# A change to a kernel

A Trainium2 kernel in Tile. Each change is traced through the code before it is run; then its result is given, and at the end why.

## The inputs

From the reference program:

~~~python
D_MODEL = 1024
BATCH = 1
SEQ = 1024
DEPTH = 1
PLE_DIM = 256
D_FF = 2816
HG_HEADS = 8
HG_DK = 128
HG_DV = 128
HG_WIDTH = HG_HEADS * HG_DK
HG_VWIDTH = HG_HEADS * HG_DV
CHUNK = 64
POOL_WINDOWS = (2, 4, 8, 16)
POOL_GROUPS = 4
POOL_CH = 128
POOL_WIDTH = POOL_GROUPS * POOL_CH
IN_SIZES = (HG_WIDTH, HG_WIDTH, HG_VWIDTH, HG_VWIDTH, POOL_WIDTH, D_MODEL, D_MODEL)
IN_COLS = HG_WIDTH * 2 + HG_VWIDTH * 2 + POOL_WIDTH + 2 * D_MODEL
EPS = 1e-6
kernel_name = "hybrid_hgrn2_pool_macaron_block"
_drawn_inputs = setup_inputs
def setup_inputs(seed: int = 0) -> dict:
    key = jax.random.key(seed)
    ks = jax.random.split(key, 26)
    L = DEPTH
    return {
        "x": jax.random.normal(ks[0], (BATCH, SEQ, D_MODEL), jnp.float32),
        "p": jax.random.normal(ks[1], (DEPTH, BATCH, SEQ, PLE_DIM), jnp.float32),
        "ffn1_norm": _gain(ks[2], (L, D_MODEL)),
        "ffn1_w1": _normal(ks[3], (L, D_MODEL, D_FF), D_MODEL),
        "ffn1_w3": _normal(ks[4], (L, D_MODEL, D_FF), D_MODEL),
        "ffn1_w2": _normal(ks[5], (L, D_FF, D_MODEL), D_FF),
        "mix_norm": _gain(ks[6], (L, D_MODEL)),
        "w_in": _normal(ks[7], (L, D_MODEL, IN_COLS), D_MODEL),
        "hgrn_lb": 0.1 * jax.random.normal(ks[8], (L + 1, HG_WIDTH), jnp.float32),
        "hgrn_onorm": _gain(ks[9], (L, HG_VWIDTH)),
        "w_branch_a": _normal(ks[10], (L, HG_VWIDTH, D_MODEL), HG_VWIDTH),
        "pool_w": _normal(ks[11], (L, POOL_GROUPS, POOL_CH, POOL_CH), POOL_CH),
        "pool_scale": _gain(ks[12], (L, POOL_WIDTH)),
        "w_branch_b": _normal(ks[13], (L, POOL_WIDTH, D_MODEL), POOL_WIDTH),
        "w_out": _normal(ks[14], (L, D_MODEL, D_MODEL), D_MODEL),
        "ffn2_norm": _gain(ks[15], (L, D_MODEL)),
        "ffn2_w1": _normal(ks[16], (L, D_MODEL, D_FF), D_MODEL),
        "ffn2_w3": _normal(ks[17], (L, D_MODEL, D_FF), D_MODEL),
        "ffn2_w2": _normal(ks[18], (L, D_FF, D_MODEL), D_FF),
        "ple_norm": _gain(ks[19], (L, D_MODEL)),
        "ple_w_gate": _normal(ks[20], (L, D_MODEL, D_MODEL), D_MODEL),
        "ple_w_proj": _normal(ks[21], (L, PLE_DIM, D_MODEL), PLE_DIM),
        "ple_post_norm": _gain(ks[22], (L, D_MODEL)),
        "final_norm": _gain(ks[23], (D_MODEL,)),
    }
def setup_inputs(seed=0):
    import zlib
    import numpy as np
    out = dict(_drawn_inputs(seed))
    spreads = {}
    factors = {'ffn1_norm': 6.679,
     'mix_norm': 4.826,
     'hgrn_lb': 8.0,
     'hgrn_onorm': 99.517,
     'pool_scale': 79.926,
     'ffn2_norm': 27.494,
     'ple_norm': 200.0,
     'ple_post_norm': 200.0,
     'final_norm': 24.628}
    for name, (base, spread) in spreads.items():
        noise = np.random.default_rng([zlib.crc32(name.encode()), seed]).standard_normal(out[name].shape)
        drawn = base * np.exp(spread * noise) if base else spread * noise
        out[name] = __import__('jax').numpy.asarray(drawn.astype(out[name].dtype))
    for name, factor in factors.items():
        out[name] = (out[name] * factor).astype(out[name].dtype)
    return out
~~~

## The kernel

This version passes the check below. Parts that the changes do not touch are left out, as marked.

~~~python
from contextlib import ExitStack
import concourse.bass as bass
import concourse.tile as tile
from concourse import mybir
from concourse._compat import with_exitstack
from concourse.masks import make_identity
F32 = mybir.dt.float32
F32R = mybir.dt.float32r
BF16 = mybir.dt.bfloat16
U32 = mybir.dt.uint32
U16 = mybir.dt.uint16
AF = mybir.ActivationFunctionType
ALU = mybir.AluOpType
P = 128
T = 1024
D = 1024
NT = T // P
KC = D // P
FC = 22
FP = FC // 2
HEADS = 8
NG = 4
HALF = 512
EPS = 1e-6
LEVELS = (1, 2, 4, 8, 16, 32, 64)
WARM = 34
ROOM = {"a": (1024, 28), "w": (1024, 12), "q": (1024, 4), "u": (512, 8), "h": (512, 5)}
BANKS = {"pA": 3, "pB": 1, "pC": 1, "aux": 3}
L, R = slice(0, HALF), slice(HALF, 2 * HALF)
@with_exitstack
def hybrid_block(ctx: ExitStack, tc: tile.TileContext, a: dict, out: bass.AP):
    nc = tc.nc
    const = ctx.enter_context(tc.tile_pool(name="const", bufs=1))
    sb = ctx.enter_context(tc.tile_pool(name="sb", bufs=1))
    psum = ctx.enter_context(tc.tile_pool(name="psum", bufs=1, space=bass.MemoryType.PSUM))
    dram = ctx.enter_context(tc.tile_pool(name="dram", bufs=1, space=bass.MemoryType.DRAM))
    n_names = [0]
    def name(s):
        n_names[0] += 1
        return f"{s}_{n_names[0]}"
    def t_(tag, s, dt=F32):
        n, bufs = ROOM[tag]
        return sb.tile([P, n], dt, tag=tag, name=name(s), bufs=bufs)
    def bank(tag, s=None):
        return psum.tile([P, HALF], F32, tag=tag, name=name(s or tag), bufs=BANKS[tag])
    def small(s, shape, dt=F32):
        return const.tile(list(shape), dt, tag=s, name=s, bufs=1)
    def in_dram(s, n=HALF):
        return dram.tile([P, n], F32, name=name(s))
    def add(o, x, y):
        nc.vector.tensor_tensor(o, x, y, ALU.add)
    def sub(o, x, y):
        nc.vector.tensor_tensor(o, x, y, ALU.subtract)
    def mul(o, x, y):
        nc.vector.tensor_tensor(o, x, y, ALU.mult)
    def pool_add(o, x, y):
        nc.gpsimd.tensor_tensor(o, x, y, ALU.add)
    def pool_sub(o, x, y):
        nc.gpsimd.tensor_tensor(o, x, y, ALU.subtract)
    ident = small("ident", [P, P])
    make_identity(nc, ident)
    mhalf = small("mhalf", [P, NT])
# ... lines 63 to 75 left out
    for t in range(16):
        nc.gpsimd.memset(invc[:, t : t + 1], 1.0 / (t + 1))
    def split(src, hi, lo):
        nc.scalar.copy(hi, src)
        nc.vector.tensor_tensor(lo, src, hi.bitcast(F32), ALU.subtract)
    def hilo(src, tag, s):
        n = src.shape[1]
        hi, lo = t_(tag, s + "h", F32R)[:, :n], t_(tag, s + "l", F32R)[:, :n]
        split(src, hi, lo)
        return hi, lo
    def hilo_half(src, tag, s):
        t = t_(tag, s, F32R)
        n = src.shape[1]
        hi, lo = t[:, :n], t[:, HALF : HALF + n]
        split(src, hi, lo)
        return hi, lo
    def halves(hl, m=HALF):
        n = hl[1].shape[1] // m
        return [(hl[0][:, c], hl[1][:, c]) for c in (slice(i * m, (i + 1) * m) for i in range(n))]
    behind, latest = [None], [None]
    def load(dst, src, at_once=False):
        with ExitStack() as turn:
            if behind[0] is not None and not at_once:
                turn.enter_context(tc.issue_after(behind[0]))
            latest[0] = nc.sync.dma_start(out=dst, in_=src).ins
        return dst
    def store(dst, src):
        latest[0] = nc.sync.dma_start(out=dst, in_=src).ins
    def mm3(ps, ah, al, bh, bl, first, last):
        kw = {"skip_group_check": True}
        nc.tensor.matmul(ps, ah, bh, start=first, stop=False, **kw)
        nc.tensor.matmul(ps, ah, bl, start=False, stop=False, **kw)
        nc.tensor.matmul(ps, al, bh, start=False, stop=last, **kw)
    def chunks(t, n=4):
        return [t[:, c * P : (c + 1) * P] for c in range(n)]
    stat_n = [0]
    def rstd(rs, ss, n):
        nc.vector.tensor_scalar(rs, ss, 1.0 / n, EPS, ALU.mult, ALU.add)
        nc.gpsimd.tensor_tensor(rs, rs, mhalf[:, : rs.shape[1]], ALU.pow)
    def stat(s, n=1):
        return const.tile([P, n], F32, tag=f"{s}{n}", name=name(s), bufs=4)
    def gain_rows(ap, tag="w"):
        return load(t_(tag, "gain"), ap.partition_broadcast(P))
# ... lines 119 to 123 left out
    NAMES = ("B11", "B21", "B22", "T1", "T2", "T3", "N4")
    def act_first(act, b11, b21):
        tile_ = t_("a", "x0h", F32R), t_("a", "x0l", F32R)
        for c, b in ((L, b11), (R, b21)):
            split(b, tile_[0][:, c], tile_[1][:, c])
        one, two = halves(tile_)
        act["B11"].append(one)
        act["B21"].append(two)
    def act_second(act, b11, b21, p12, b22, g, ng):
        t1, t3 = t_("w", "t1"), t_("w", "t3")
        nc.vector.scalar_tensor_tensor(t1[:, L], p12, g, b11, ALU.mult, ALU.subtract)
        nc.vector.scalar_tensor_tensor(t3[:, L], p12, ng, b22, ALU.mult, ALU.add)
        sub(t1[:, R], b22, t1[:, L])
        sub(t3[:, R], b21, t1[:, R])
        for t, names in ((t1, ("T1", "T2")), (t3, ("T3", "N4"))):
            for n_, hl in zip(names, halves(hilo(t, "a", "x" + names[0]))):
                act[n_].append(hl)
    def new_act():
        return {n_: [] for n_ in NAMES}
    def normed_rows(x, ts):
        res = []
        for t in ts:
            xn = t_("a", "xn")
            ss, rs = stat("ss"), stat("rs")
            nc.scalar.activation(xn, x[t], AF.Square, accum_out=ss)
            nc.vector.tensor_scalar(rs, ss, D * EPS, None, ALU.add)
            nc.gpsimd.tensor_tensor(rs, rs, mhalf[:, :1], ALU.pow)
            nc.scalar.mul(xn, x[t], rs[:, 0:1])
            res.append(xn)
        return res
    def turned(xn, kc, tag="aux"):
        ps = bank(tag, "tr")
        for t in range(4):
            nc.tensor.transpose(ps[:, t * P : (t + 1) * P], xn[t][:, kc * P : (kc + 1) * P], ident)
        return ps
    pow_last = [None]
    def scales(x, ts, whole=False):
        diag = t_("h", "diag")
        for i, t in enumerate(ts):
# ... lines 163 to 176 left out
        return diag
    def turned_by(x, ts, diag, kc, tag="aux"):
        ps = bank(tag, "tr")
        for i, t in enumerate(ts):
            c = slice(i * P, (i + 1) * P)
            nc.tensor.matmul(
                ps[:, c], x[t][:, kc * P : (kc + 1) * P], diag[:, c], start=True, stop=True
            )
        return ps
    def norm_act(x, which, tr="aux", beside=None):
        act = new_act()
        b1 = {}
# ... lines 189 to 191 left out
        def rows():
            xn.extend([scales(x, range(4), True)] if beside else normed_rows(x, range(4)))
        def first():
            for kc in range(KC):
                ps = turned_by(x, range(4), xn[0], kc, tr) if beside else turned(xn, kc, tr)
                b1[kc] = t_(("u", "h")[kc >= 6], "b1")
                if beside and kc % 2:
                    nc.vector.tensor_scalar(b1[kc], ps, g[:, kc : kc + 1], None, ALU.mult)
                else:
                    nc.scalar.mul(b1[kc], ps, g[:, kc : kc + 1])
                if kc % 2:
                    act_first(act, b1[kc - 1], b1[kc])
# ... lines 204 to 223 left out
    SIDES = {
# ... lines 225 to 227 left out
    waiting = []
    def flushed():
        while waiting:
            yield from waiting.pop(0)()
    def flush():
        for _ in flushed():
            pass
    def pair(wa, wb, act, tiles, on11, on22, on21, on12, lead=False, late=False,
             third=False, raws=(None, None, None)):
        c1, c2, c3 = tiles
        w = {}
        def product(i, ps, start):
            s, b = SIDES[i]
            hi, lo = w[s]
            for k in range(4):
                c = slice(k * P, (k + 1) * P)
                mm3(ps, hi[:, c], lo[:, c], *act[b][k], start and k == 0, k == 3)
                yield False
        def raw(src, s):
            return load(t_("w", s), src)
        def sums(ra, rb):
            s = t_("w", "s1")
            pool_add(s[:, L], rb[:, L], rb[:, R])
            pool_sub(s[:, R], s[:, L], ra[:, L])
            w["S1"], w["S2"] = halves(hilo(s, "w", "ws"))
            w["A22"] = hilo_half(rb[:, R], "w", "wd")
            pool_sub(rb[:, L], ra[:, L], rb[:, L])
            pool_sub(rb[:, R], ra[:, R], s[:, R])
            w["S3"], w["S4"] = halves(hilo(rb, "w", "wt"))
# ... lines 257 to 266 left out
        for _ in zip(product(1, pa, True), product(2, pc, True)):
# ... lines 268 to 282 left out
        pb = bank("pB")
# ... lines 284 to 286 left out
        else:
            nc.scalar.copy(c2, pa)
        yield from product(5, pb, True)
        yield from product(7, pa, False)
        nc.scalar.copy(c3, pa)
        add(c3, c3, pb)
        on22(c3)
        if third:
            add(c2, c2, pb)
        def rest():
            yield from product(4, pa, False)
            on21(pa)
            if not third:
                yield from product(3, pb, False)
                add(c2, c2, pb)
            on12(c2)
        waiting.append(rest)
    def steps(it, n=9):
        for end in it:
            n -= end
            if not n:
                return
    LEADS = 3
    starts, leads = [], []
    begun = []
    def run_pair(*args, raws=(None, None, None), **kw):
        if not starts:
            yield from pair(*args, **kw)
            return
        late = not begun or len(leads) == LEADS - 1
        third = bool(begun) and len(leads) < LEADS - 1
        leads.append(pair(*args, **kw, lead=True, late=late, third=third, raws=raws))
        if len(leads) < LEADS:
            return
        second = starts.pop()
        for it in leads:
            steps(it, 1)
        if not begun:
            begun.append(True)
            steps(leads[0], 2)
            steps(leads[1], 2)
# ... lines 328 to 330 left out
            while leads:
                steps(leads.pop(0))
            return
        steps(leads[0], 1)
# ... lines 335 to 347 left out
        while leads:
            steps(leads.pop(0))
    ORDER = (1, 2, 5, 6, 3, 7, 4)
    TOK_TAGS = ("pA", "pA", "pA", "pB"), ("pC", "aux", "aux", "aux")
    def tok(items, lhs, rhs, read, between={}, ahead=2):
        banks = [None] * 4, [None] * 4
        def operands(of, i, qs):
            return sum((of(i, q) for q in (qs if isinstance(qs, tuple) else (qs,))), [])
        sides = {lhs: ([], 2), rhs: ([], ahead)}
        def trace(of, at):
            if at < len(items):
                sides[of][0].append(operands(of, *items[at]))
        for at in range(ahead):
            for of, (_, n) in sides.items():
                if at < n:
                    trace(of, at)
        for at, (i, q) in enumerate(items):
            for of, (_, n) in sides.items():
                trace(of, at + n)
            ls, rs = (made.pop(0) for made, _ in sides.values())
            line = int(i in (2, 5, 3))
            start = i in (1, 2, 5) and not any(i == p for p, _ in items[:at])
            last = not any(i == p for p, _ in items[at + 1 :])
            for j in range(4):
                if start:
                    banks[line][j] = bank(TOK_TAGS[line][j])
                ps = banks[line][j]
                c = slice(j * P, (j + 1) * P)
                for k, ((ah, al), (bh, bl)) in enumerate(zip(ls, rs)):
                    mm3(ps, ah[:, c], al[:, c], bh, bl, start and k == 0, last and k == len(ls) - 1)
                if last:
                    read(i, j, ps)
            if (i, q) in between:
                between[i, q]()
    def ffn_up(act, w1, w3, gs, after=None, raws={}):
        chunk = []
        def one(c):
            g, c3 = t_("q", "g"), t_("u", "c3")
            g1, g2 = g[:, L], g[:, R]
            def silu(t):
                nc.scalar.activation(t, t, AF.Silu)
            def on12(t):
                silu(t)
                mul(g2, g2, c3)
                chunk.append((g1, g2))
                if len(chunk) == 2:
                    sums(c // 2)
            steps(run_pair(
                w1[c], w3[c], act, (g1, g2, c3),
                silu, lambda t: None, lambda ps: mul(g1, g1, ps), on12,
                raws=raws.get(c, (None, None, None)),
            ))
        def sums(p):
# ... lines 401 to 410 left out
            ):
                c = slice((p % 2) * HALF, (p % 2 + 1) * HALF)
                store(gs[n_][p // 2][:, c], t)
        for c in range(FC):
            one(c)
            if after and c in after:
                after[c]()
        flush()
    QUARTERS = ("B11", "B12", "B21", "B22")
    def weight_sums(w, to, q, c):
        b11, b12, b21, b22 = (
            load(t_("h", "q" + n_), w[q][i][:, c]) for i, n_ in enumerate(QUARTERS)
        )
        t1 = t_("h", "qT1")
        sub(t1, b12, b11)
        sub(b12, b22, b12)
        sub(b22, b22, t1)
        sub(b21, b21, b22)
        for n_, t in (("T1", t1), ("T2", b22), ("T3", b12), ("N4", b21)):
            store(to[n_][q][:, c], t)
    def sums_of(w, to, at):
        todo = [(q, c) for q in range(2) for c in (L, R)]
        return {c: (lambda t=t: weight_sums(w, to, *t)) for c, t in zip(at, todo)}
    def ffn_down(x_src, w2, gs, first):
        x = [None] * NT
        there = {}
        def cols(q):
            return slice(0, HALF if q == 5 else 2 * HALF)
        def side(b, q):
            if (b, q) in there:
# ... lines 441 to 455 left out
        def lhs(i, q):
            c = cols(q)
            s = load(t_("a", "gr")[:, c], gs[SIDES[i][0]][q][:, c])
            return halves(hilo(s, "a" if i in (7, 4) else "w", "g"))
        def rhs(i, q):
            b = SIDES[i][1]
            t = side(b, q)
            res = halves(hilo(t, "w", "w2"))
            if b == "T2":
                n4 = there["N4", q] = side("B21", q)
                sub(n4, n4, t)
            if (i, q) in ((1, 3), (2, 3)):
                for t in range(4 * i - 4, 4 * i):
                    x[t] = load(t_("q" if t < 4 else "a", "x"), x_src[t])
            return res
        def read(i, j, ps):
            for t, d in {
                1: ((j, L),), 2: ((j, L),), 6: ((j, R),), 5: ((4 + j, R),), 3: ((j, R),),
                7: ((4 + j, R),), 4: ((4 + j, L),),
            }[i]:
                xs = x[t][:, d]
                nc.vector.scalar_tensor_tensor(xs, ps, 0.5, xs, ALU.mult, ALU.add)
        rows, go = first
        tok([(i, q) for i in ORDER for q in range(6)][:-2] + [(4, (4, 5))], lhs, rhs, read,
            {(3, 5): lambda: rows(x), (7, 5): lambda: go(x)})
        return x
    lbr = small("lbr", [P, 2, HEADS])
    load(lbr, a["hgrn_lb"])
    lmax = small("lmax", [P, HEADS])
    nc.vector.tensor_tensor(lmax, lbr[:, 0, :], lbr[:, 1, :], ALU.max)
    for i in range(2):
# ... lines 487 to 491 left out
    nc.vector.reciprocal(lsum, lsum)
    lb = small("lb", [P, HEADS])
    mul(lb, lex[:, 0, :], lsum)
    lb1 = small("lb1", [P, HEADS])
    nc.vector.tensor_scalar(lb1, lb, -1.0, 1.0, ALU.mult, ALU.add)
    e_dram = [in_dram(f"e_dram{t}", D) for t in range(NT)]
    x_dram = [in_dram(f"x_dram{t}", D) for t in range(NT)]
    gs_dram = {n_: [in_dram(f"gs{n_}_{q}", D) for q in range(6)]
               for n_ in ("A11", "A12", "A22", "S1", "S2", "S3", "S4")}
    def two_halves(s, n):
        return [[in_dram(f"{s}{i}_{half}") for half in range(2)] for i in range(n)]
    v_dram, og_dram, o_dram = (two_halves(s, HEADS) for s in ("v_dram", "og_dram", "o_dram"))
    ga_dram, gb_dram, yb_dram, y_dram = (
        two_halves(s, KC) for s in ("ga_dram", "gb_dram", "yb_dram", "y_dram")
    )
    m_dram = two_halves("m_dram", NG)
    wo_dram, wg_dram = (
        {n_: [in_dram(f"{s}{n_}_{q}", D) for q in range(2)] for n_ in ("T1", "T2", "T3", "N4")}
        for s in ("wo", "wg")
    )
    warm = sb.tile([P, HALF], BF16, tag="h", name="warm", bufs=ROOM["h"][1])
    nc.vector.memset(warm, 1.0)
    ps = bank("pA")
    for _ in range(WARM):
        nc.tensor.matmul(ps, warm[:, :P], warm, start=True, stop=True)
    pw_src = (
        a["p"].rearrange("k p t -> p k t"),
        a["ple_w_proj"].rearrange("(k p) d -> p k d", p=P),
    )
    def pw(j, i):
        r = t_("q", "pw")
        load(r.rearrange("p (k n) -> p k n", k=2), pw_src[j][:, :, i * HALF : (i + 1) * HALF])
        return r
    e_ss = small("e_ss", [P, NT, 2])
    def embed(ts):
        for t in ts:
            c = slice((t % 4) * P, (t % 4 + 1) * P)
            for d, b in enumerate(("pB", "aux")):
                ps = bank(b)
                for k in range(2):
                    (ph, pl), (wh, wl) = parts[2 + t // 4][k], parts[d][k]
                    mm3(ps, ph[:, c], pl[:, c], wh, wl, k == 0, k == 1)
                e = t_("u", "e")
                nc.scalar.copy(e, ps)
                store(e_dram[t][:, d * HALF : (d + 1) * HALF], e)
    parts, gp = [], []
    def norm_embed(t):
        if not gp:
            for c in (L, R):
                gp.append(load(t_("u", "gp"), a["ple_post_norm"][c].partition_broadcast(P)))
        es, sq = [], bank("aux", "sq")
        for d, c in enumerate((L, R)):
            es.append(load(t_("u", "e"), e_dram[t][:, c]))
            nc.scalar.activation(sq, es[d], AF.Square, accum_out=e_ss[:, t, d : d + 1])
        rs = stat("rs")
        add(rs, e_ss[:, t, 0:1], e_ss[:, t, 1:2])
        rstd(rs, rs, D)
        for d, c in enumerate((L, R)):
            nc.vector.scalar_tensor_tensor(
                es[d], es[d], rs[:, 0:1], gp[d], ALU.mult, ALU.mult
            )
            store(e_dram[t][:, c], es[d])
    w1, w3 = a["ffn1_w1"], a["ffn1_w3"]
    x = [load(t_("a", "x"), a["x"][t * P : (t + 1) * P, :]) for t in range(4)]
# ... lines 556 to 559 left out
    now = {0: range(2), 2: range(2, 6), 4: range(6, 8), 6: ()}
    act, rows_0, first, second = norm_act(x, 0, beside=lambda kc: embed(now[kc]))
    rows_0()
    raws[0] = ra, load(t_("w", "rb"), w3[0]), halves(hilo(ra, "a", "wa"))
    first()
    parts.extend(halves(hilo(r, t, "pw")) for t, r in parts_of)
    starts.append(second())
    ffn_up(act, w1, w3, gs_dram,
           {**{2 + t: (lambda t=t: norm_embed(t)) for t in range(NT)},
            **sums_of(a["w_out"], wo_dram, (10, 12, 14, 16))}, raws)
    mix = {}
    def to_next(which):
        def rows(x):
            mix["act"], rows, mix["first"], mix["second"] = norm_act(x, which)
            rows()
        def go(x):
            mix["first"]()
            for t in range(4):
                store(x_dram[t], x[t])
        return rows, go
    def rest_of(x):
        def second():
            yield from mix["second"]()
            for t in range(4, NT):
                store(x_dram[t], x[t])
        starts.append(second())
        return mix["act"]
    x = ffn_down([a["x"][t * P : (t + 1) * P, :] for t in range(NT)], a["ffn1_w2"], gs_dram,
                 to_next(1))
    act = rest_of(x)
    onorm = load(small("onorm", [P, HEADS]), a["hgrn_onorm"])
    pscale = load(small("pscale", [P, NG]), a["pool_scale"])
    w_in = a["w_in"]
    scores = [small(f"score{i}", [P, 4, P]) for i in range(2)]
    for s in scores:
        nc.vector.memset(s, 0.0)
    Q, F, V, OG, PU, GA, GB = 0, 8, 16, 24, 32, 36, 44
    heads = {}
    def qf_pair(h):
        qk, f = [t_("q", "qk") for _ in range(2)], [t_("u", "f") for _ in range(2)]
        heads[h] = qk, f
        made = set()
        def k_(half):
            if half in made:
                nc.scalar.activation(qk[half][:, R], f[half], AF.Copy, scale=-1.0, bias=1.0)
            made.add(half)
        def q_(half):
            def go(q):
                k = qk[half][:, R]
                nc.scalar.activation(k, q, AF.Sigmoid)
                mul(q, q, k)
                k_(half)
            return go
        def f_(half):
            def go(src):
                nc.scalar.activation(f[half], src, AF.Sigmoid)
                nc.vector.tensor_scalar(
                    f[half], f[half], lb1[:, h : h + 1], lb[:, h : h + 1], ALU.mult, ALU.add
                )
                k_(half)
            return go
        yield from run_pair(w_in[Q + h], w_in[F + h], act, (qk[0][:, L], qk[1][:, L], f[1]),
                 q_(0), f_(1), f_(0), q_(1))
    def out_pair(wa, wb, act_, done):
        c1, c2, c3, c4 = (t_("u", "o") for _ in range(4))
        yield from run_pair(
            wa, wb, act_, (c1, c2, c3),
            lambda s: done(0, 0, c1, c1), lambda s: done(1, 1, c3, c3),
            lambda ps: done(1, 0, c4, ps), lambda s: done(0, 1, c2, c2),
        )
    v_there = set()
    def v_pair(h):
        def done(i, half, t, src):
            if src is not t:
                nc.scalar.copy(t, src)
            store(v_dram[h + i][half], t)
            v_there.add((h + i, half))
        yield from out_pair(w_in[V + h], w_in[V + h + 1], act, done)
    og_there, og_last = set(), [None]
    def og_pair(h):
        def done(i, half, t, src):
            if src is not t:
                nc.scalar.activation(t, src, AF.Sigmoid)
                mul(t, t, src)
            else:
                s = t_("h", "sg")
                nc.scalar.activation(s, t, AF.Sigmoid)
                mul(t, t, s)
            store(og_dram[h + i][half], t)
            og_there.add((h + i, half))
        yield from out_pair(w_in[OG + h], w_in[OG + h + 1], act, done)
    def gate_pair(at, j, dst):
        def done(i, half, t, src):
            nc.scalar.activation(t, src, AF.Sigmoid)
            store(dst[j + i][half], t)
        yield from out_pair(w_in[at + j], w_in[at + j + 1], act, done)
    means, pooled = [], []
    def beside_means(it):
        for part in it:
            yield part
            while means and next(means[0], 0) == 0:
                means.pop(0)
        while means:
            for _ in means.pop(0):
                pass
    def pool_means(g, u):
        win = 2 << g
        cur, sh = u, 1
        while sh < win:
            both = t_("w", "pw")
            nxt = [both[:, L], both[:, R]]
            for half in range(2):
                c, n = cur[half], nxt[half]
                add(n[:, sh:], c[:, sh:], c[:, :-sh])
                if half == 0:
                    nc.vector.tensor_copy(n[:, :sh], c[:, :sh])
                else:
                    add(n[:, :sh], c[:, :sh], cur[0][:, HALF - sh :])
                yield
            cur = nxt
            sh *= 2
        mul(cur[0][:, :win], cur[0][:, :win], invc[:, :win])
        sub(u[0][:, :win], cur[0][:, :win], u[0][:, :win])
        for half in range(2):
            lo = 0 if half else win
            nc.vector.scalar_tensor_tensor(
                u[half][:, lo:], cur[half][:, lo:], 1.0 / win, u[half][:, lo:],
                ALU.mult, ALU.subtract,
            )
            yield
        pooled.append((g, u))
    def pool_maps():
        r = t_("h", "pwr")
        load(r.rearrange("p (g d) -> p g d", g=NG), a["pool_w"].rearrange("g c d -> c g d"))
        wh, wl = hilo_half(r, "w", "pwhl")
        todo = [(g, half, u[half]) for g, u in pooled for half in range(2)]
        pooled.clear()
        parts = [hilo_half(u, "w", "pb") for _, _, u in todo[:3]]
        for _ in range(5):
            yield False
        for i, (g, half, u) in enumerate(todo):
            gc = slice(g * P, (g + 1) * P)
            if i + 3 < len(todo):
                parts.append(hilo_half(todo[i + 3][2], "w", "pb"))
            ps = bank("aux")
            mm3(ps, wh[:, gc], wl[:, gc], *parts.pop(0), True, True)
            nc.scalar.mul(u, ps, pscale[:, g : g + 1])
            store(m_dram[g][half], u)
            yield False
    def pool_pair(g):
        got = {}
        def done(i, half, t, src):
            if src is not t:
                nc.scalar.copy(t, src)
            got[i, half] = t
            for k in range(2):
                if (k, 0) in got and (k, 1) in got:
                    means.append(pool_means(g + k, [got.pop((k, 0)), got.pop((k, 1))]))
        yield from out_pair(w_in[PU + g], w_in[PU + g + 1], act, done)
    states = {}
    decays = [lbr[:, i, :4] for i in range(2)]
    def view(t, offset, dims):
        return bass.AP(t.tensor, t.offset + offset, [list(t.ap[0])] + dims)
    def hgrn(h, half):
        qk, f = heads[h][0][half], heads[h][1][half]
        q, k = qk[:, L], qk[:, R]
        qc, kc = chunks(q), chunks(k)
        sc = scores[half]
        yield
        ps = bank("aux")
        for p_, k_, q_ in zip(chunks(ps), kc, qc):
            nc.tensor.matmul(p_, k_, q_, start=True, stop=True)
        mul(q, q, f)
        nc.vector.copy_predicated(
            sc, ident.bitcast(U32).unsqueeze(1).to_broadcast([P, 4, P]),
            ps.rearrange("p (c t) -> p c t", c=4),
        )
        tots = {1: f}
        tot = t_("h", "tot")
        for hh in LEVELS:
            yield
            n = 64 // hh
            ps = bank("aux").rearrange("p (c x) -> p c x", c=4)
            m = 64 if hh == 64 else P
            for c in range(4):
                right = qc[c].rearrange("p (a two h) -> p a two h", two=2, h=hh)[:, :, 1, :]
                nc.tensor.matmul(ps[:m, c, :64], kc[c][:, :m], right, start=True, stop=True)
            na = HALF // (2 * hh)
            both = view(qk, hh, [[HALF - hh, 2], [2 * hh, na], [1, hh]])
            by = view(tots[hh], 0, [[1, 2], [2, na], [0, hh]])
            mul(both, both, by)
            if hh < 32:
                s4 = sc.rearrange("p c (a two h) -> p c a two h", two=2, h=hh)[:, :, :, 1, :]
                nc.vector.copy_predicated(
                    s4,
                    masks[hh].bitcast(U16).unsqueeze(1).unsqueeze(3).to_broadcast([P, 4, n, hh]),
                    ps[:, :, :64].rearrange("p c (a h) -> p c a h", h=hh),
                )
            else:
                for a_ in range(n):
                    rows = slice(2 * hh * a_, 2 * hh * a_ + hh)
                    nc.scalar.copy(
                        sc[rows, :, 2 * hh * a_ + hh : 2 * hh * (a_ + 1)],
                        ps[rows, :, hh * a_ : hh * (a_ + 1)],
                    )
            at = HALF - HALF // hh
            pv = tots[hh].rearrange("p (a two) -> p a two", two=2)
            tots[2 * hh] = decays[half] if hh == 64 else tot[:, at : at + na]
            mul(tots[2 * hh], pv[:, :, 0], pv[:, :, 1])
            if hh == 4:
                assert (h, half) in v_there
                v = load(t_("h", "v"), v_dram[h][half], True)
        yield
        ps = bank("aux")
        for p_, v_ in zip(chunks(ps), chunks(v)):
            nc.tensor.transpose(p_, v_, ident)
        nc.scalar.copy(v, ps)
        vc = chunks(v)
        need = 4 - half
        yield
        ps = bank("aux")
        for p_, a_ in zip(chunks(ps)[:need], kc):
            nc.tensor.transpose(p_, a_, ident)
        nc.scalar.copy(k[:, : need * P], ps[:, : need * P])
        assert (h, half) in og_there
        og = load(t_("h", "og"), og_dram[h][half], True)
        og_last[0] = latest[0]
        yield
        ps = bank("aux")
        for p_, a_, b_ in zip(chunks(ps)[:need], kc, vc):
            nc.tensor.matmul(p_, a_, b_, start=True, stop=True)
        befores = []
        state = states.get(h)
        for c, (s_, p_) in enumerate(zip(chunks(f), chunks(ps))):
            befores.append(state)
            if c == need:
                break
            if state is None:
                nc.vector.tensor_copy(s_, p_)
            else:
                nc.vector.scalar_tensor_tensor(
                    s_, state, decays[half][:, c : c + 1], p_, ALU.mult, ALU.add
                )
            state = s_
        states[h] = state
        yield
        ps = bank("aux")
        for c, p_ in enumerate(chunks(ps)):
            s_ = befores[c]
            nc.tensor.matmul(p_, sc[:, c, :], vc[c], start=True, stop=s_ is None)
            if s_ is not None:
                nc.tensor.matmul(p_, qc[c], s_, start=False, stop=True)
        rs = const.tile([P, 4], F32, tag="rso", name=name("rso"), bufs=2)
        for c, (o_, p_) in enumerate(zip(qc, chunks(ps))):
            nc.scalar.activation(o_, p_, AF.Square, accum_out=rs[:, c : c + 1])
        rstd(rs, rs, P)
        nc.vector.tensor_tensor(
            q.rearrange("p (c t) -> p c t", c=4), ps.rearrange("p (c t) -> p c t", c=4),
            rs.unsqueeze(2).to_broadcast([P, 4, P]), ALU.mult,
        )
        def turn():
            ps = bank("aux")
            for p_, a_ in zip(chunks(ps), qc):
                nc.tensor.transpose(p_, a_, ident)
            nc.vector.scalar_tensor_tensor(og, ps, onorm[:, h : h + 1], og, ALU.mult, ALU.mult)
            store(o_dram[h][half], og)
        turns.append(turn)
    GROUPS = 12
    turns = []
    def head(h):
        two = [hgrn(h, half) for half in range(2)]
        for it in two:
            next(it)
        for i in range(GROUPS):
            for it in two:
                next(it, None)
            if i in (1, 2) and turns:
                turns.pop(0)()
            yield
    def among(its, groups, n):
        parts = (p for it in its for p in it if not p)
        done = 0
        for i, _ in enumerate(groups, 1):
            while done * GROUPS < i * n:
                next(parts, None)
                done += 1
        for k, _ in enumerate(parts):
            if k in (1, 4) and turns:
                turns.pop(0)()
    PAIR = 28
    def around(first, acts, *its):
        yield first
        next(acts)
        for it in its[:-1]:
            yield it
        next(acts)
        yield its[-1]
    more = {
        0: lambda: (pool_pair(0), beside_means(qf_pair(1)), pool_maps(),
                    gate_pair(GB, 0, gb_dram)),
        2: lambda: (pool_pair(2), beside_means(qf_pair(3)), pool_maps(),
                    gate_pair(GB, 2, gb_dram)),
        4: lambda: (qf_pair(5), gate_pair(GB, 4, gb_dram), gate_pair(GB, 6, gb_dram)),
        6: lambda: (qf_pair(7), gate_pair(GA, 0, ga_dram), gate_pair(GA, 2, ga_dram)),
        7: lambda: around(gate_pair(GA, 4, ga_dram), act_b(), gate_pair(GA, 6, ga_dram), flushed(),
                          branch_b(0)),
    }
    for it in (v_pair(0), qf_pair(0), og_pair(0)):
        steps(it)
    m_parts = []
    def act_b():
        behind[0] = latest[0]
        for g in range(NG):
            m = t_("q", "m")
            for half, c in enumerate((L, R)):
                load(m[:, c], m_dram[g][half])
            m_parts.append(halves(hilo(m, "a", "m")))
        m_last, behind[0] = latest[0], None
        yield True
        behind[0] = m_last
        yield True
    def branch_b(j):
        r = load(t_("w", "rw")[:, :HALF], a["w_branch_b"][j])
        wh, wl = hilo_half(r, "w", "wb")
        for half, cols in enumerate((L, R)):
            gb = load(t_("u", "gb"), gb_dram[j][half])
            ps = bank("pA", "yb")
            for i, g in enumerate((0, 2, 1, 3)):
                c = slice(i * P, (i + 1) * P)
                mm3(ps, wh[:, c], wl[:, c], *m_parts[g][half], i == 0, i == 3)
                yield False
            mul(gb, ps, gb)
            store(yb_dram[j][half], gb)
    with tc.manual_schedule(engines={nc.tensor.engine}):
        for h in range(HEADS):
            its = more[h]() if h in more else (v_pair(h + 1), qf_pair(h + 1), og_pair(h + 1))
            among(its, head(h), (66 if h == 7 else 3 * PAIR + 9 * (h in (0, 2))))
        while turns:
            turns.pop(0)()
    behind[0] = og_last[0]
    act_a = new_act()
    def load_act(i):
        b1, b2 = t_("q", "b1"), t_("q", "b2")
        for b, half in ((b1, 0), (b2, 1)):
            for c, at in ((L, 2 * i), (R, 2 * i + 1)):
                load(b[:, c], o_dram[at][half])
        b11, b21, b12, b22 = b1[:, L], b1[:, R], b2[:, L], b2[:, R]
        def put(names, hl):
            for n_, p in zip(names, halves(hl)):
                act_a[n_].append(p)
        put(("B11", "B21"), hilo(b1, "a", "x0"))
        act_a["B22"].append(hilo_half(b22, "a", "x3"))
        sub(b11, b12, b11)
        sub(b12, b22, b12)
        sub(b22, b22, b11)
        sub(b21, b21, b22)
        put(("T1", "N4"), hilo(b1, "a", "xT1"))
        put(("T3", "T2"), hilo(b2, "a", "xT3"))
    for j in range(1, KC):
        steps(branch_b(j))
        if j % 2:
            load_act(j // 2)
    behind[0] = latest[0]
    for j in range(0, KC, 2):
        def done(i, half, t, src, j=j):
            both = t_("q", "gy")
            ga = load(both[:, L], ga_dram[j + i][half])
            yb = load(both[:, R], yb_dram[j + i][half])
            mul(t, src, ga)
            add(t, t, yb)
            store(y_dram[j + i][half], t)
        steps(out_pair(a["w_branch_a"][j], a["w_branch_a"][j + 1], act_a, done))
    flush()
    def tok_sides(act_of, w, ws):
        f32 = {}
        def side(n_, q):
            if (n_, q) in f32:
                return f32[n_, q]
            if n_ in ("A11", "A12", "A21", "A22"):
                t = act_of(n_, q)
            elif n_ == "S3":
                t = side("A11", q)
# ... lines 942 to 954 left out
        def lhs(i, q):
            n_ = SIDES[i][0]
            res = halves(hilo(side(n_, q), "a", "y"))
            if n_ == "S2":
                side("S4", q)
            return res
        def rhs(i, q):
            n_ = SIDES[i][1]
            src = w[q][QUARTERS.index(n_)] if n_ in QUARTERS else ws[n_][q]
            return halves(hilo(load(t_("a", "r" + n_), src), "w", "wo"))
        return lhs, rhs
    PLACES = {"A11": (0, 0), "A21": (0, 1), "A12": (1, 0), "A22": (1, 1)}
    def y_of(n_, q):
        odd, half = PLACES[n_]
        t = t_("a", "y")
        for i, c in enumerate((L, R)):
            load(t[:, c], y_dram[4 * q + 2 * i + odd][half])
        return t
    x = [None] * NT
    def read(i, j, ps):
        for t, d in {
            1: ((j, L),), 2: ((j, L),), 6: ((j, R),), 5: ((4 + j, R),), 3: ((j, R),),
            7: ((4 + j, R),), 4: ((4 + j, L),),
        }[i]:
            if x[t] is None:
                x[t] = load(t_("q" if t < 4 else "a", "x"), x_dram[t])
            add(x[t][:, d], ps, x[t][:, d])
    rows_2, go_2 = to_next(2)
    tok([(i, q) for q in range(2) for i in (1, 2)] + [(i, q) for i in ORDER[2:] for q in range(2)],
        *tok_sides(y_of, a["w_out"], wo_dram), read,
        {(3, 1): lambda: rows_2(x), (7, 1): lambda: go_2(x)}, 4)
    act = rest_of(x)
    behind[0] = None
# ... lines 988 to 990 left out
    def gate_rows(x):
        rows["xn"] = normed_rows(x, range(4))
    def turned_rows(x, half=0):
        ts = range(4 * half, 4 * half + 4)
        xn = scales(x, ts) if half else rows["xn"]
        names = ("A21", "A22") if half else ("A11", "A12")
        for q in range(2):
            for n_ in names:
                rows[n_, q] = t_("a", "b")
            for i, c in enumerate((L, R)):
                for odd, n_ in enumerate(names):
                    kc = 4 * q + 2 * i + odd
                    ps = turned_by(x, ts, xn, kc) if half else turned(xn, kc)
                    nc.scalar.mul(rows[n_, q][:, c], ps, gains[:, 3, kc : kc + 1])
    x = ffn_down(x_dram, a["ffn2_w2"], gs_dram, (gate_rows, turned_rows))
    gf = gain_rows(a["final_norm"], "a")
# ... lines 1007 to 1010 left out
    def gate(t, d, src, s):
# ... lines 1012 to 1015 left out
        def add_on():
            mul(s, s, en)
            add(xc, xc, s)
            nc.scalar.activation(s, xc, AF.Square, accum_out=ssf[:, t, d : d + 1])
            n_done[t] += 1
            return final if n_done[t] == 2 else gained
        def gained():
            first_of[t] = d
            mul(xc, xc, gf[:, c])
        def final():
            rs = stat("rs")
            add(rs, ssf[:, t, 0:1], ssf[:, t, 1:2])
            rstd(rs, rs, D)
            of = (L, R)[first_of[t]]
            nc.scalar.mul(x[t][:, of], x[t][:, of], rs[:, 0:1])
            nc.vector.scalar_tensor_tensor(xc, xc, rs[:, 0:1], gf[:, c], ALU.mult, ALU.mult)
            for c_ in (of, c):
                store(out[t * P : (t + 1) * P, c_], x[t][:, c_])
        return add_on
    first_of = {}
    def go_on(new=None):
        todo = later[:]
        later[:] = [new] if new else []
        for f in todo:
            if more := f():
                later.append(more)
    def read(i, j, ps):
        if i in (1, 6, 5):
# ... lines 1044 to 1046 left out
        if i == 4:
            new = gate(4 + j, 0, ps, t_("u", "g"))
        else:
            at, t, d = {2: (1, j, 0), 3: (6, j, 1), 7: (5, 4 + j, 1)}[i]
            g = kept.pop((at, j))
            add(g, g, ps)
            new = gate(t, d, g, g)
        if i == 7 and j == 0:
            order.enter_context(tc.manual_schedule(engines={nc.vector.engine, nc.scalar.engine}))
        go_on(new)
        if i in (2, 3) and j == 3:
            while later:
                go_on()
    order = ExitStack()
    tok([(i, q) for i in ORDER for q in range(2)][:-2] + [(4, (0, 1))],
        *tok_sides(lambda n_, q: rows[n_, q], a["ple_w_gate"], wg_dram), read,
        {(1, 1): lambda: turned_rows(x, 1)}, 4)
    while later:
        go_on()
    order.close()
def layout(inputs):
    import numpy as np
    v = {k: np.asarray(x) for k, x in inputs.items()}
    def cols(w):
        k, c = w.shape
        w = w.reshape(k // (2 * P), 2, P, c // P, P)
        return w.transpose(3, 2, 1, 0, 4).reshape(c // P, P, k)
    def quarters(w):
        k = w.shape[0]
        w = w.reshape(k // (4 * P), 2, 2, P, 2, HALF)
        return w.transpose(0, 2, 4, 3, 1, 5).reshape(k // (4 * P), 4, P, 2 * HALF)
    def w2(w):
        w = np.concatenate([w, w[: 2 * P]]).reshape(6 * 4 * P, D)
        return quarters(w)
    r = {
        "x": v["x"][0],
        "p": v["p"][0, 0].T.reshape(2, P, T),
        "hgrn_lb": v["hgrn_lb"].reshape(2, HEADS, P).transpose(2, 0, 1),
        "hgrn_onorm": v["hgrn_onorm"][0].reshape(HEADS, P).T,
        "pool_scale": v["pool_scale"][0].reshape(NG, P).T,
        "pool_w": v["pool_w"][0],
# ... lines 1088 to 1103 left out
def kernel(**inputs):
    import concourse.bacc as bacc
    import numpy as np
    from concourse.bass_utils import run_bass_kernel_spmd
    arrays = layout(inputs)
    nc = bacc.Bacc("TRN2", target_bir_lowering=False, num_devices=1)
    aps = {
        k: nc.dram_tensor(
# ... lines 1112 to 1115 left out
    out = nc.dram_tensor("out_0_dram", (T, D), mybir.dt.from_np(np.dtype("float32")), kind="ExternalOutput").ap()
# ... lines 1117 to 1121 left out
~~~

## The check

Each version is built for the chip and then run in the instruction-level simulator with its race detector on. The run must end, and the outputs must be finite and agree with the reference within bounds. A version can fail by a data race, a semaphore race, a deadlock, NaN or inf, wrong values, a read of memory that it has not written, or a refusal by the build. The simulator fills memory that was never written with NaN and refuses most reads of bytes that still belong to an earlier tile. Tile gives a tile its slot at its first write; tiles of one tag take their slots in the order in which the code first writes them, while other ready work may be reordered; a deadlock over slots is found when the kernel is built.

## Change 1, to the kernel above

~~~diff
--- before.py
+++ after.py
@@ -689,14 +689,13 @@
             yield
         pooled.append((g, u))
     def pool_maps():
-        r = t_("h", "pwr")
+        r = t_("w", "pwr")[:, :HALF]
         load(r.rearrange("p (g d) -> p g d", g=NG), a["pool_w"].rearrange("g c d -> c g d"))
         wh, wl = hilo_half(r, "w", "pwhl")
         todo = [(g, half, u[half]) for g, u in pooled for half in range(2)]
         pooled.clear()
         parts = [hilo_half(u, "w", "pb") for _, _, u in todo[:3]]
-        for _ in range(5):
-            yield False
+        yield False
         for i, (g, half, u) in enumerate(todo):
             gc = slice(g * P, (g + 1) * P)
             if i + 3 < len(todo):
@@ -706,6 +705,13 @@
             nc.scalar.mul(u, ps, pscale[:, g : g + 1])
             store(m_dram[g][half], u)
             yield False
+    def maps_beside(it):
+        maps = pool_maps()
+        for n, part in enumerate(it):
+            yield part
+            if n == 16:
+                next(maps)
+        yield from maps
     def pool_pair(g):
         got = {}
         def done(i, half, t, src):
@@ -855,10 +861,10 @@
         next(acts)
         yield its[-1]
     more = {
-        0: lambda: (pool_pair(0), beside_means(qf_pair(1)), pool_maps(),
-                    gate_pair(GB, 0, gb_dram)),
-        2: lambda: (pool_pair(2), beside_means(qf_pair(3)), pool_maps(),
-                    gate_pair(GB, 2, gb_dram)),
+        0: lambda: (pool_pair(0), beside_means(qf_pair(1)),
+                    maps_beside(gate_pair(GB, 0, gb_dram))),
+        2: lambda: (pool_pair(2), beside_means(qf_pair(3)),
+                    maps_beside(gate_pair(GB, 2, gb_dram))),
         4: lambda: (qf_pair(5), gate_pair(GB, 4, gb_dram), gate_pair(GB, 6, gb_dram)),
         6: lambda: (qf_pair(7), gate_pair(GA, 0, ga_dram), gate_pair(GA, 2, ga_dram)),
         7: lambda: around(gate_pair(GA, 4, ga_dram), act_b(), gate_pair(GA, 6, ga_dram), flushed(),
@@ -893,7 +899,7 @@
     with tc.manual_schedule(engines={nc.tensor.engine}):
         for h in range(HEADS):
             its = more[h]() if h in more else (v_pair(h + 1), qf_pair(h + 1), og_pair(h + 1))
-            among(its, head(h), (66 if h == 7 else 3 * PAIR + 9 * (h in (0, 2))))
+            among(its, head(h), (66 if h == 7 else 3 * PAIR + 4 * (h in (0, 2))))
         while turns:
             turns.pop(0)()
     behind[0] = og_last[0]
~~~

### Trace

1. Hunks in order.
 - `pool_maps`: `pwr` moves from tag "h" (5 slots) to a half of a "w" tile (12 slots). Five idle yields become one.
 - New `maps_beside(it)`: starts the maps after part n = 16 of another pair and runs the rest of them after it.
 - `more[0]` and `more[2]`: the maps used to run between `qf_pair` and `gate_pair`. They now start inside `gate_pair` and end after it. Tags touched: "u", "w", bank "aux".
 - `among`: the extra count goes from 9 to 4.

2. `r = t_("w", "pwr")[:, :HALF]`: is the shape right? The "w" tile is F32 with 1024 columns and the slice is 512, viewed as 4 groups of 128. The load fills all 512, and `hilo_half` has n = 512, so its two halves are :512 and 512:1024. The same values reach `wh` and `wl`; this closes on the load line.

3. Are the means ready when `todo` reads `pooled`? `pool_pair`'s last two quadrants arrive when its `rest` is flushed, inside `qf_pair`. The last line of `beside_means` drains `means` at the end of `qf_pair`. The maps start 17 parts later, so `pooled` holds 2 groups and `todo` holds 8 entries.

4. Count for `among`. Before: 3·28 + 13 = 97 parts against n = 93, 4 over. Now the first map yield is swallowed by `next(maps)`, leaving 8: 84 + 8 = 92 against 84 + 4 = 88, again 4 over. The trailing loop runs k = 0..3 and pops one turn at k = 1, as before. The count agrees.

5. Tag "w" at n = 16. Tiles alive there: the gate pair's `ws` (2), `wd` (1) and `wt` (2), from the printed `sums`, and the `wt` (2) of `qf_pair(1)`, whose product 3 in `rest` is not over. The maps add `pwr`, `pwhl` and three `pb`, making 12 of 12. During the maps: `wd`, `wt`, `pwhl` and up to four `pb`, about 8. The next pair's generator has not started, because `its` is consumed lazily. No shortage shows here; the unseen lines of `pair` could hold another tile.

6. Tag "u" has 8 slots (`"u": (512, 8)`). Who holds them when `gate_pair(GB, 0, ...)` runs under h = 0?
 - `heads[0]`: two `f` tiles. `hgrn` writes its states into `chunks(f)` and reads them as `s_` in the last matmuls.
 - `pool_pair(0)`: c1..c4, four "o" tiles, kept as `u` until `nc.scalar.mul(u, ps, ...)` and `store(m_dram[g][half], u)` in the maps.
 - `qf_pair(1)`: `f[1]` through c3, and `f[0]` through `on21` in `rest`, which is flushed in the following pair.
 The total is 2 + 4 + 2 = 8, exactly full. In the earlier order the maps freed four before `gate_pair` wrote its own c1..c4.

7. Can `heads[0]`'s `f` be freed in time? After the priming `next`, index 0 of `head` reaches the first level's yield, indices 1 to 7 run the seven level bodies, 8 the v transposes, 9 the k transposes, 10 the state matmuls, and 11 the final matmuls with `nc.tensor.matmul(p_, qc[c], s_, ...)`. Half 1's first `s_` lies in half 0's `f`, so both tiles live to index 11. `among` emits index 11 only after `done * 12 >= 11 * 88 = 968`, that is, after 81 parts.

8. Can the pool tiles be freed in time? At n = 16 only `next(maps)` runs: load, splits, the first yield. The eight `mm3` and `scalar.mul` come from `yield from maps`, after the gate pair's last part (part 84). So nothing frees them earlier in PE order.

9. When does `gate_pair` first write its "u" tiles? Its parts are 57 to 84 when a pair is 28 parts. The code between `zip(product(1...), product(2...))` and `pb = bank("pB")` is left out, and so is the place of the flush. What is printed: pB has one buffer, and `rest` of `qf_pair(1)` still uses its `pb` in `product(3, pb, False)` after `on21(pa)`. So the flush, and with it the write of `f[0]`, must precede the new pair's first write to pB. `nc.scalar.copy(c2, pa)` is printed in an `else` before `product(5, pb, True)`. Its condition is unseen, yet c2 has to capture `pa` before `product(7, pa, False)` adds to it, because `add(c2, c2, pb)` follows in `rest`.

10. Best case for slots: c1 is written before `f[0]`. Seven are held, c1 takes the eighth, is activated, stored and released, and `f[0]` takes that slot. Then c2 needs a ninth. Worse case: `f[0]` comes first and c1 itself already finds nothing. In both cases a ScalarE or VectorE write that reads `pa` has no slot.

11. Does that block the PE? `product(7, pa, False)` writes the bank that the c2 copy reads, so its first matmul waits for that copy. The gate pair's last four parts are 81 to 84, and the printed end of `pair` makes them product 7. Part 81 is product 7 with k = 0, emitted before index 11 of the head (step 7: after 81 parts). If the zipped products gave fewer parts, product 7 would come earlier still.

12. The loop over `tc.manual_schedule(engines={nc.tensor.engine})` fixes the PE order as written, so the head's final matmuls cannot be moved ahead of part 81. The cycle: the c2 copy waits for a "u" slot. The slot waits for `f`'s last matmul in head 0, or for the maps. Both stand behind product 7 in PE order, and product 7 waits for the c2 copy. The other holder, `heads[1]`'s `f`, is needed by head 1, later again. The margin is a single part on the most favourable reading.

13. h = 2 has the same shape: `heads[2]`'s `f` (2), `pool_pair(2)` (4), `heads[3]`'s `f` (2), then gate c2.

14. Remaining: bank "aux" has 3 buffers. The maps' `mm3` still take one each and release it after the `scalar.mul`. `m_dram` is still stored long before `act_b` loads it under h = 7. Neither yields wrong data.

15. Weighing: values and ordering of data look intact; the Tile-inserted waits follow the moved code. The fault is slot room in tag "u", which does not depend on run-time chance, since PE order and first-write order are both fixed. It should surface as a slot deadlock at build. The residue of doubt is the hidden lines of `pair`, where the part count decides the one-part margin.

Verdict before the run: it deadlocks (chance of passing: 12 in 100).

### Result

The version deadlocked.

~~~text
DeadlockException: Deadlock detected!
Tile tot_1277_6683 (needed by I-6753, InstTensorTensor from kernel.py::55) is waiting for a slot of tag 'h' of pool 'sb' (bufs=5); all of that tag's slots are held by og_1254_6502, og_1256_6509, tot_1275_6675, v_1204_6173, v_1206_6183.
Tile o_1236_6421 (needed by I-6579, InstTensorCopy from kernel.py::288) is waiting for a slot of tag 'u' of pool 'sb' (bufs=8); all of that tag's slots are held by f_1072_5491, f_1073_5492, f_1209_6207, f_1210_6208, o_1181_6025, o_1182_6026, o_1183_6027, o_1184_6028.
Tile s1_1286_6696 (needed by I-6697, InstTensorTensor from kernel.py::57) is waiting for a slot of tag 'w' of pool 'sb' (bufs=12); all of that tag's slots are held by pb_1259_6528, pb_1260_6531, pb_1261_6534, pb_1269_6641, pwhl_1258_6525, ra_1282_6688, rb_1285_6694, wah_1283_6690, wal_1284_6691, wd_1246_6439, wth_1247_6444, wtl_1248_6445.
If the tiles on a line above must be live at the same time, raise bufs= for their tag or give some of them another tag.
  line 1123, in kernel: with tile.TileContext(nc) as tc:
~~~

## Trying a fix

Steps 10 to 12 found it: `o_1236` is the gate pair's c2, waiting in tag 'u', whose 8 slots hold four `f` and `o_1181` to `o_1184`. A repair has to put the maps' matmuls before product 7 in PE order, still beside the gate pair.

~~~diff
--- before.py
+++ after.py
@@ -712,5 +712,6 @@
             if n == 16:
                 next(maps)
-        yield from maps
+            if n == 18:
+                yield from maps
     def pool_pair(g):
         got = {}
~~~

The four map parts now precede products 5 and 7, so the pool tiles can leave tag 'u' without waiting for c2. The `among` total stays 28 + 28 + 32 = 88. Up to n = 16 the order is unchanged. The fourth `pb` comes earlier beside `ws`, `wd`, `wt` and the `wt` of `qf_pair(1)`, up to 12 of 12 'w' slots. Left-out lines of `pair` could still shift the parts or hold another slot, in 'w' or in bank "aux". Chance of passing: 80 in 100.

The patched version passed the check.

The run confirms, by its build and not on a chip, that no slot deadlock is left, for h = 2 also, which shares `maps_beside`. It cures the fault; all four map parts now run inside the gate pair, and none is left for after its end. "A repair has to put" is too strong: other tiles for the results could serve. The places of products 5 and 7 by n, and the "w" count, rested on left-out lines of `pair`.

## Why change 1 failed

A tile takes its slot at its first write and keeps it until its last access, and `tc.manual_schedule` holds TensorE to the written order. That a tile takes its slot at its first write comes from the setup. A holder whose last reader stands behind an instruction that waits for a slot of the same tag can then never leave, if no other slot of the tag can come free. In the passing kernel `pool_maps()` ran wholly before `gate_pair`, so its four tiles were free by then. The "h" and "w" lines of the message are likely consequences.

On a chip. The build stops while the instructions are being ordered, so no program exists and nothing reaches a chip.

The trace in hindsight. Step 12 decided it, on the slot count of step 6, step 7 and a c2 copy that product 7 waits for. Step 3 is false in its count: 2 groups of 2 halves make 4 entries in `todo`, not 8. So step 4 is false as well: the parts were 84 + 9 = 93 against 93 before and are 84 + 4 = 88 against 88 now, none over, and the trailing loop finds no parts. Step 8's eight `mm3` are likewise four; its conclusion does not depend on this. Steps 9 to 11 rested on left-out lines of `pair`. The first result settles step 10's doubt in favour of its first case: c1 had its slot and gave it back, and c2 needs a ninth. Step 5's eight "w" tiles are all in the message; the other four belong to a later pair. Step 13's h = 2 case was not seen failing by itself; the patched version passes with it.

To carry over. When work that frees tiles is moved behind or into another generator under a fixed engine order, count each tag's live tiles at the new generator's first writes. Where they leave too few slots, check that enough holders can finish their last access without waiting, directly or through the fixed order, for the write that needs the slot.
